# Fourier-mixing phase: spectrum tiles moved to a seven-slot ring, and PSUM banks reassigned for the last group's sequence DFT, the output projection and the following norm

A Trainium2 kernel in raw Bass, reviewed for correctness before it was run.

## The reference

~~~python
import jax, jax.numpy as jnp
from jax import lax
import numpy as np
D_MODEL = 1024
BATCH = 1
SEQ = 512
DEPTH = 2
GRID_W = 64
CTX_LEN = 256
N_MIXERS = 3
N_MOD = 9
D_FF = 2816
EPS = 1e-6
N_FOURIER_GROUPS = 4
D_CONV = D_MODEL
CONV_K = 31
N_HEADS = 16
HEAD_DIM = D_MODEL // N_HEADS
WIN_R = 8
WIN_C = 16
Q_BLOCK_C = 16
K_BAND_C = 32
N_COL_BLOCKS = GRID_W // Q_BLOCK_C
NEG_INF = -1e30
N_LAYERS_A = len(range(0, DEPTH, N_MIXERS))
N_LAYERS_B = len(range(1, DEPTH, N_MIXERS))
N_LAYERS_C = len(range(2, DEPTH, N_MIXERS))
kernel_name = "hybrid_fnet_conformer_natten_prefix_dit"
def rms_norm(x):
    xf = x.astype(jnp.float32)
    return (xf * lax.rsqrt(jnp.mean(xf * xf, axis=-1, keepdims=True) + EPS)).astype(x.dtype)
def head_rms_norm(t, gain):
    tf = t.astype(jnp.float32)
    return (tf * lax.rsqrt(jnp.mean(tf * tf, axis=-1, keepdims=True) + EPS)).astype(t.dtype) * gain
def modulate(h, shift, scale):
    return h * (1 + scale) + shift
def swiglu(h, w_in, w_out):
    g, u = jnp.split(h @ w_in, 2, axis=-1)
    return (jax.nn.silu(g) * u) @ w_out
def fourier_mix(h, w_out, b_out):
    b, l, d = h.shape
    hg = h.astype(jnp.float32).reshape(b, l, N_FOURIER_GROUPS, d // N_FOURIER_GROUPS)
    f = jnp.fft.fft2(hg, axes=(1, 3), norm="ortho").real
    return f.reshape(b, l, d).astype(h.dtype) @ w_out + b_out
def conformer_conv(h, w_in, b_in, w_dw, b_dw, ln_g, ln_b, w_out, b_out):
    a, g = jnp.split(h @ w_in + b_in, 2, axis=-1)
    u = a * jax.nn.sigmoid(g)
    u = lax.conv_general_dilated(
        u, w_dw[:, None, :], window_strides=(1,),
        padding=[(CONV_K // 2, CONV_K // 2)],
        dimension_numbers=("NWC", "WIO", "NWC"),
        feature_group_count=D_CONV) + b_dw
    uf = u.astype(jnp.float32)
    mu = jnp.mean(uf, axis=-1, keepdims=True)
    var = jnp.mean(jnp.square(uf - mu), axis=-1, keepdims=True)
    u = ((uf - mu) * lax.rsqrt(var + EPS)).astype(u.dtype) * ln_g + ln_b
    return jax.nn.silu(u) @ w_out + b_out
def neighbourhood_attention(a, ac, w_qkv, q_gain, k_gain, rpb, w_o, ctx_out):
    b, l, d = a.shape
    rows = l // GRID_W
    kr = min(WIN_R, rows)
    n_lat = kr * K_BAND_C
    scale = HEAD_DIM ** -0.5
    H, hd, ncb, qbc, kbc = N_HEADS, HEAD_DIM, N_COL_BLOCKS, Q_BLOCK_C, K_BAND_C
    q, k, v = jnp.split(a @ w_qkv, 3, axis=-1)
    q = head_rms_norm(q.reshape(b, l, H, hd), q_gain)
    k = head_rms_norm(k.reshape(b, l, H, hd), k_gain)
    v = v.reshape(b, l, H, hd)
    qc_, kc, vc = jnp.split(ac @ w_qkv, 3, axis=-1)
    n_ctx = ac.shape[1]
    kc = head_rms_norm(kc.reshape(b, n_ctx, H, hd), k_gain)
    vc = vc.reshape(b, n_ctx, H, hd)
    jb = np.arange(ncb)
    band0 = np.clip(jb * qbc - WIN_C // 2, 0, GRID_W - kbc)
    band_cols = band0[:, None] + np.arange(kbc)
    q_cols = jb[:, None] * qbc + np.arange(qbc)
    win0 = np.clip(q_cols - WIN_C // 2, 0, GRID_W - WIN_C)
    kcol = band_cols[:, None, None, :]
    w0 = win0[:, :, None, None]
    col_ok = np.broadcast_to((kcol >= w0) & (kcol < w0 + WIN_C), (ncb, qbc, kr, kbc)).reshape(ncb, qbc, n_lat)
    dc_idx = np.broadcast_to(np.clip(kcol - q_cols[:, :, None, None] + WIN_C - 1, 0, 2 * WIN_C - 2),
                             (ncb, qbc, kr, kbc))
    q_grid = q.reshape(b, rows, ncb, qbc, H, hd)
    k_grid = k.reshape(b, rows, GRID_W, H, hd)
    v_grid = v.reshape(b, rows, GRID_W, H, hd)
    def row_block(r):
        rs = jnp.clip(r - kr // 2, 0, rows - kr)
        q_r = lax.dynamic_index_in_dim(q_grid, r, axis=1, keepdims=False)
        def band(t):
            t = lax.dynamic_slice_in_dim(t, rs, kr, axis=1)[:, :, band_cols]
            return jnp.moveaxis(t, 2, 1).reshape(b, ncb, n_lat, H, hd)
        k_r, v_r = band(k_grid), band(v_grid)
        dr_idx = (rs - r + WIN_R - 1) + jnp.arange(kr)
        bias = rpb[:, dr_idx[None, None, :, None], dc_idx].reshape(H, ncb, qbc, n_lat).astype(jnp.float32)
        s_lat = jnp.einsum('bjqhd,bjnhd->bhjqn', q_r, k_r).astype(jnp.float32) * scale + bias
        s_lat = jnp.where(col_ok, s_lat, NEG_INF)
        s_ctx = jnp.einsum('bjqhd,bchd->bhjqc', q_r, kc).astype(jnp.float32) * scale
        p = jax.nn.softmax(jnp.concatenate([s_lat, s_ctx], axis=-1), axis=-1).astype(v.dtype)
        return (jnp.einsum('bhjqn,bjnhd->bjqhd', p[..., :n_lat], v_r)
                + jnp.einsum('bhjqc,bchd->bjqhd', p[..., n_lat:], vc))
    o = lax.map(row_block, jnp.arange(rows))
    y = jnp.moveaxis(o, 0, 1).reshape(b, l, d) @ w_o
    y_ctx = None
    if ctx_out:
        qc = head_rms_norm(qc_.reshape(b, n_ctx, H, hd), q_gain)
        s = jnp.einsum('bqhd,bkhd->bhqk', qc, kc).astype(jnp.float32) * scale
        pc = jax.nn.softmax(s, axis=-1).astype(vc.dtype)
        y_ctx = jnp.einsum('bhqk,bkhd->bqhd', pc, vc).reshape(b, n_ctx, d) @ w_o
    return y, y_ctx
def setup_inputs(seed: int = 0) -> dict:
    key = jax.random.key(seed)
    ks = jax.random.split(key, 24)
    D = D_MODEL
    def nrm(k, shape, s):
        return jax.random.normal(k, shape, jnp.float32) * s
    return {
        "x": nrm(ks[0], (BATCH, SEQ, D), 1.0),
        "c": nrm(ks[1], (BATCH, D), 1.0),
        "ctx": nrm(ks[2], (BATCH, CTX_LEN, D), 1.0),
        "c_ctx": nrm(ks[3], (D,), 1.0),
        "w_mod": nrm(ks[4], (DEPTH, D, N_MOD * D), 0.5 * D ** -0.5),
        "b_mod": nrm(ks[5], (DEPTH, N_MOD * D), 0.02),
        "w_ff_in": nrm(ks[6], (DEPTH, 2, D, 2 * D_FF), D ** -0.5),
        "w_ff_out": nrm(ks[7], (DEPTH, 2, D_FF, D), D_FF ** -0.5),
        "fnet_w_out": nrm(ks[8], (N_LAYERS_A, D, D), D ** -0.5),
        "fnet_b_out": nrm(ks[9], (N_LAYERS_A, D), 0.02),
        "conv_w_in": nrm(ks[10], (N_LAYERS_B, D, 2 * D_CONV), D ** -0.5),
        "conv_b_in": nrm(ks[11], (N_LAYERS_B, 2 * D_CONV), 0.02),
        "conv_w_dw": nrm(ks[12], (N_LAYERS_B, CONV_K, D_CONV), CONV_K ** -0.5),
        "conv_b_dw": nrm(ks[13], (N_LAYERS_B, D_CONV), 0.02),
        "conv_ln_g": 1.0 + nrm(ks[14], (N_LAYERS_B, D_CONV), 0.02),
        "conv_ln_b": nrm(ks[15], (N_LAYERS_B, D_CONV), 0.02),
        "conv_w_out": nrm(ks[16], (N_LAYERS_B, D_CONV, D), D_CONV ** -0.5),
        "conv_b_out": nrm(ks[17], (N_LAYERS_B, D), 0.02),
        "na_w_qkv": nrm(ks[18], (N_LAYERS_C, D, 3 * D), D ** -0.5),
        "na_q_gain": 1.0 + nrm(ks[19], (N_LAYERS_C, HEAD_DIM), 0.02),
        "na_k_gain": 1.0 + nrm(ks[20], (N_LAYERS_C, HEAD_DIM), 0.02),
        "na_rpb": nrm(ks[21], (N_LAYERS_C, N_HEADS, 2 * WIN_R - 1, 2 * WIN_C - 1), 0.1),
        "na_w_o": nrm(ks[22], (N_LAYERS_C, D, D), D ** -0.5),
    }
def reference(x, c, ctx, c_ctx, w_mod, b_mod, w_ff_in, w_ff_out, fnet_w_out, fnet_b_out,
              conv_w_in, conv_b_in, conv_w_dw, conv_b_dw, conv_ln_g, conv_ln_b, conv_w_out, conv_b_out,
              na_w_qkv, na_q_gain, na_k_gain, na_rpb, na_w_o):
    silu_c = jax.nn.silu(c)
    silu_cc = jax.nn.silu(c_ctx)
    h, hc = x, ctx
    for i in range(DEPTH):
        kind = i % N_MIXERS
        slot = i // N_MIXERS
        ctx_post = i < DEPTH - 1
        ctx_pre = ctx_post or kind == 2
        m = jnp.split((silu_c @ w_mod[i] + b_mod[i])[:, None, :], N_MOD, axis=-1)
        mc = jnp.split((silu_cc @ w_mod[i] + b_mod[i])[None, None, :], N_MOD, axis=-1)
        h = h + 0.5 * m[2] * swiglu(modulate(rms_norm(h), m[0], m[1]), w_ff_in[i, 0], w_ff_out[i, 0])
        if ctx_pre:
            hc = hc + 0.5 * mc[2] * swiglu(modulate(rms_norm(hc), mc[0], mc[1]), w_ff_in[i, 0], w_ff_out[i, 0])
        a = modulate(rms_norm(h), m[3], m[4])
        yc = None
        if kind == 0:
            y = fourier_mix(a, fnet_w_out[slot], fnet_b_out[slot])
            if ctx_post:
                yc = fourier_mix(modulate(rms_norm(hc), mc[3], mc[4]), fnet_w_out[slot], fnet_b_out[slot])
        elif kind == 1:
            cp = (conv_w_in[slot], conv_b_in[slot], conv_w_dw[slot], conv_b_dw[slot],
                  conv_ln_g[slot], conv_ln_b[slot], conv_w_out[slot], conv_b_out[slot])
            y = conformer_conv(a, *cp)
            if ctx_post:
                yc = conformer_conv(modulate(rms_norm(hc), mc[3], mc[4]), *cp)
        else:
            ac = modulate(rms_norm(hc), mc[3], mc[4])
            y, yc = neighbourhood_attention(a, ac, na_w_qkv[slot], na_q_gain[slot], na_k_gain[slot],
                                            na_rpb[slot], na_w_o[slot], ctx_post)
        h = h + m[5] * y
        if ctx_post:
            hc = hc + mc[5] * yc
        h = h + 0.5 * m[8] * swiglu(modulate(rms_norm(h), m[6], m[7]), w_ff_in[i, 1], w_ff_out[i, 1])
        if ctx_post:
            hc = hc + 0.5 * mc[8] * swiglu(modulate(rms_norm(hc), mc[6], mc[7]), w_ff_in[i, 1], w_ff_out[i, 1])
    return h
_drawn_inputs = setup_inputs
def setup_inputs(seed=0):
    import zlib
    import numpy as np
    out = dict(_drawn_inputs(seed))
    spreads = {}
    factors = {'fnet_b_out': 8.0,
     'conv_b_in': 8.0,
     'conv_b_dw': 8.0,
     'conv_ln_g': 8.0,
     'conv_ln_b': 8.0,
     'conv_b_out': 8.0}
    for name, (base, spread) in spreads.items():
        noise = np.random.default_rng([zlib.crc32(name.encode()), seed]).standard_normal(out[name].shape)
        drawn = base * np.exp(spread * noise) if base else spread * noise
        out[name] = __import__('jax').numpy.asarray(drawn.astype(out[name].dtype))
    for name, factor in factors.items():
        out[name] = (out[name] * factor).astype(out[name].dtype)
    return out
~~~

## The kernel before

This version passed the check below.

Parts that the change does not touch are left out, as marked.

~~~python
from contextlib import ExitStack
import numpy as np
import concourse.bass as bass
from concourse import mybir
F32 = mybir.dt.float32
F32R = mybir.dt.float32r
ALU = mybir.AluOpType
ACT = mybir.ActivationFunctionType
P = 128
EPS = 1e-6
N_GROUPS = 4
def hybrid_backbone(nc, x, c, w_mod, b_mod, w_ff_in, w_ff_out, fnet_w_out, fnet_b_out, conv_w_in,
                    conv_b_in, conv_w_dw, conv_b_dw, conv_ln_g, conv_ln_b, conv_w_out, conv_b_out,
                    dft_pair, out):
    T = x.shape[1]
    D = x.shape[2]
    KD = D // P
    TC = T // P
    FF = w_ff_out.shape[2]
    NI = FF // (2 * P)
    TAPS = conv_w_dw.shape[1]
    HALO = TAPS // 2
    NV = 9
    MU = 512
    UC = MU // P
    NMU = NV * D // MU
    GW = D // N_GROUPS
    assert T == 512 and D == 1024 and FF == NI * 2 * P and NI % 2 == 1 and GW == 2 * P
    HEAD = 4
    ROWS = 2 * NMU
    HEAD_ROW = ROWS - HEAD
    FF_UNIT0 = [HEAD, HEAD + NI + 1, HEAD + 2 * (NI + 1), None]
    UNIT_STEPS = [NI - 1, NI - 1, 2 * NMU - FF_UNIT0[2] - 2]
    LOOP_STEPS = [4, 4, 2, 4]
    assert NI == 11 and UNIT_STEPS[2] == 6
    NE = 6
    SIGMOID_EARLY = 3
    SPLIT = [(NE, 11)] * (KD - 2) + [(10, 9), (15, 6)]
    PE_TAPS = [list(range(e)) for e, _ in SPLIT]
    POOL_TAPS = [list(range(e, e + p)) for e, p in SPLIT]
    DVE_TAPS = [list(range(e + p, TAPS)) for e, p in SPLIT]
    assert sum(e - NE for e, _ in SPLIT) <= 13
    def before(ch, taps, less=0):
        return sum(len(t) - less for t in taps[:ch])
    TERMS = 4
    FFA, FNET, FFB, FFC, CONV, FFD = range(6)
    FF_PHASE = [FFA, FFB, FFC, FFD]
    seen = [0, 0, 0]
    def place(b, n=1):
        seen[b] += n
        return b, seen[b] - n
    UP, DOWN, DOWN_LAST, FIRST = {}, {}, {}, {}
    WO_UNITS = {}
    x_, y_, z_ = 0, 1, 2
    FIRST[FFA] = [place(x_), place(y_)]
    for ph, f in ((FFA, 0), (FNET, None), (FFB, 1), (FFC, 2), (CONV, None), (FFD, 3)):
        nxt = ph + 1
        if f is not None:
# ... lines 59 to 63 left out
            if ph != FFD:
                FIRST[nxt] = [place(x_), place(y_)]
        elif ph == FNET:
            WO_UNITS[ph] = [place(z_), place(x_), place(y_), place(z_)]
            FIRST[nxt] = [place(x_), place(y_)]
        else:
            CONV_UNITS = FIRST[ph] + [place((x_, y_, z_)[ch % 3]) for ch in range(2, KD)]
            WO_UNITS[ph] = [place(z_), place(x_), place(y_), place(z_)]
            FIRST[nxt] = [place(x_), place(y_)]
    PAIR = {FFA: 0, FNET: NI, FFB: NI + 3, FFC: 2 * NI + 3, CONV: 3 * NI + 3, FFD: 3 * NI + 9}
    TAIL = {FFA: 0, FFB: NI, FFC: 2 * NI, FFD: 3 * NI}
    HB = {"x": 0, FFA: KD}
    PROJ = [(o, None) for o in range(KD - 2)] + [(o, hf) for hf in range(2) for o in (KD - 2, KD - 1)]
# ... lines 77 to 79 left out
    HN = [1, 2, 3, 4, 6]
    NORM_MOD = [4, 4, 6, 6, 7]
    NORM_FF = {1: 0, 3: 1, 4: 2}
    NORM_PROJ = {2: FNET, 6: CONV}
    HALF_ADDS = KD - 2
    HT = T // 2
    HALF = [slice(0, HT), slice(HT, T)]
    def last_round_h(f):
        return HB[FF_PHASE[f]] + KD * (NI - 1)
    def h_ready(n, hf, o):
        if n in NORM_FF:
            return last_round_h(NORM_FF[n]) + KD * hf + o + 1
        first = HB[NORM_PROJ[n]]
        return first + o + 1 if o < KD - 2 else first + KD - 2 + 2 * hf + (o - KD + 2) + 1
    MOD_CALLS = [(0, 2, 0), (2, 4, HEAD), (4, NI + 3, HEAD + 2), (NI + 3, NI + 5, NI + 5),
                 (NI + 5, 2 * NI + 4, NI + 7), (2 * NI + 4, 2 * NMU - 2, 2 * NI + 6)]
    MOD_T_BANK = [0, 6, 0, 6, 0, 0]
    HC = GW // 2 + 1
    NK = T // 2 + 2
    SEQ = [(0, 1), (1, 1), (0, 0), (1, 0)]
    GATE_MOD = [3, 5, 6, 7]
    ADDS = KD - 1
    WO_ORDER = [4 * q + j + 2 * dd for q in range(2) for j in range(2) for dd in range(2)]
    IN_ORDER = list(range(KD))
    OUT_ORDER = [(2 * hf + t, half) for hf in range(2) for half in range(2) for t in range(2)]
    OUT_BY_ACT = [0, 1, 2, 3, 5, 7]
    ctx = ExitStack()
    with ctx:
        def sb(name, shape, dt=F32):
            return ctx.enter_context(nc.sbuf_tensor(name, shape, dt))
        def sem(name):
            return ctx.enter_context(nc.semaphore(name))
        h = sb("h", [P, KD, T])
        a_hi = sb("a_hi", [P, KD, T], F32R)
        a_lo = sb("a_lo", [P, KD, T], F32R)
        p_hi = sb("p_hi", [P, 2, 2, T], F32R)
        p_lo = sb("p_lo", [P, 2, 2, T], F32R)
        w_hi = [sb(f"w_hi{b}", [P, 16, P], F32R) for b in range(3)]
        w_lo = [sb(f"w_lo{b}", [P, 16, P], F32R) for b in range(3)]
        raw_pair = [sb(f"raw_pair{s}", [P, 16, 2, P]) for s in range(2)]
        raw_down = sb("raw_down", [P, 16, P])
# ... lines 121 to 136 left out
        mod = sb("mod", [P, 2, NV * KD])
        bmod = sb("bmod", [P, 2, NV * KD])
        vecs = sb("vecs", [P, 64])
        wdw = sb("wdw", [P, KD, TAPS])
        silu_c = sb("silu_c", [P, KD])
        half_gate = sb("half_gate", [P, 4, KD])
        mix_bias = sb("mix_bias", [P, 2, KD])
        tok_std = sb("tok_std", [P, TC])
        tok_rstd = sb("tok_rstd", [P, TC])
        eps_col = sb("eps_col", [P, 1])
        table_dummy = sb("table_dummy", [P, 1])
        vec_rows = tmp_c[0:64, 1, 0:P]
        bmod_rows = tmp_c[0:NV * KD, 0, 0:2 * P].rearrange("k (l p) -> k l p", l=2)
        wdw_rows = raw_down[0:TAPS, 0:KD]
        y_conv = raw_mod[:].rearrange("p a b n -> p (a b) n")
        y_hi = p_hi[:].rearrange("p a b n -> p (a b) n")
        y_lo = p_lo[:].rearrange("p a b n -> p (a b) n")
        extra_taps = [tmp_b[:].rearrange("p a n -> p (a n)")[:, m * P:(m + 1) * P] for m in range(8)]
        extra_taps += [mod_acc[:, m * P:(m + 1) * P] for m in range(4)] + [tap_last[:]]
        pool_acc = tmp_c
        pool_term = raw_down[:].rearrange("p a n -> p (a n)").rearrange("p (s n) -> p s n", s=TERMS)
        diag = tmp_b[:, 0].rearrange("p (t n) -> p t n", t=TC)
        x_rows = raw_mod[:].rearrange("p a b n -> p (a b n)").rearrange("p (t d) -> p t d", t=TC)
        out_rows = [raw_pair[s][:].rearrange("p a b n -> p (a b n)").rearrange("p (t d) -> p t d", t=TC)
                    for s in range(2)]
        slot_rows = [raw_pair[s][:].rearrange("p a b n -> p (a b n)").rearrange("p (k n) -> p k n", k=KD)
                     for s in range(2)]
        head_rows = [slot_rows[1], slot_rows[1], slot_rows[0], raw_mod[:].rearrange("p a b n -> p (a b) n")]
        C_COL, B_IN, B_DW, LN_G, LN_B, B_OUT, B_FNET = 0, 8, 24, 32, 40, 48, 56
        ps = [ctx.enter_context(nc.psum_tensor(f"bank{b}", [P, 512], F32)) for b in range(8)]
        TOK_BANK, RSTD_BANK, MEAN_BANK, MOD_BANK, Y_SUM_BANK = 4, 5, 6, 7, 7
        HEAD_BANK = {2: 2, 3: 3}
        HALF_BANK = {1: (3, 5), 2: (4, 5), 3: (3, 5), 4: (3, 5), 6: (4, 5)}
        def tok_bank(n, hf):
            return ps[HALF_BANK[n][hf]][:, 0:2]
        def half_tmp(k):
            return (tmp_b if k % 4 < 2 else tmp_c)[:, k % 2]
        def rstd_bank(n, hf):
            return ps[HALF_BANK[n][hf]][:, HT:T]
        q_rows = tmp_a
        f_rows = tmp_b
        FT = HC * 2
        table_tile = [w[b][:].rearrange("p a n -> p (a n)") for w in (w_hi, w_lo) for b in (FIRST[FNET][0][0],
                                                                                       FIRST[FNET][1][0])]
        def channel_table(part, kk):
            return table_tile[2 * part][:, kk * FT:(kk + 1) * FT]
        def sequence_table(part, t, s):
            tile = table_tile[2 * part + (1 if t < TC - 1 else 0)]
            first = t * 2 * NK if t < TC - 1 else 2 * FT
            return tile[:, first + s * NK:first + (s + 1) * NK]
        s_c_in = sem("c_loaded")
        s_vec_in = sem("vec_loaded")
        s_x_in = sem("x_loaded")
        s_head_in = [sem(f"head_half_loaded{n}") for n in range(2 * HEAD)]
        s_pair_in = [sem(f"pair_loaded{s}") for s in range(2)]
        s_down_in = sem("down_loaded")
        s_mod_in = [sem(f"mod_half_loaded{n}") for n in range(2)]
        s_out = sem("out_stored")
# ... lines 195 to 241 left out
        s_spec = sem("spectrum_ready")
        s_y_hi = sem("y_hi_ready")
        s_y = sem("y_ready")
        s_seq = sem("sequence_dft_ready")
        s_q = sem("sine_part_copied")
        s_fold = sem("f_folded")
        s_f_hi = sem("f_hi_ready")
        s_f = sem("f_ready")
# ... lines 250 to 264 left out
        def up_weights(f):
            return w_ff_in[f // 2, f % 2].rearrange("(k p) n -> p k n", p=P)
        def down_weights(f):
            return w_ff_out[f // 2, f % 2].rearrange("(j p) n -> p j n", p=P)
        def tap_matrix(ch, j):
            extra = [len(t) - NE for t in PE_TAPS]
            if j < extra[ch]:
                return extra_taps[sum(extra[:ch]) + j]
            return tap_mats[:, ch % 2, j - extra[ch]]
        def layer_unit(unit):
            return unit // NMU, unit % NMU
        @block.sync
        def _(sp):
# ... lines 278 to 296 left out
            def mod_unit(layer, col):
                v = w_mod[layer].rearrange("(k p) n -> p k n", p=P)
                return [v[:, 4 * half:4 * half + 4, bass.ds(col, MU)] for half in range(2)]
            def mod_loads(unit, layer, col):
                for half, src in enumerate(mod_unit(layer, col)):
# ... lines 302 to 392 left out
            for n, (t, half) in enumerate(OUT_ORDER):
                sp.wait_ge(s_out_row, n + 1)
                sp.dma_start(out[0, t * P:(t + 1) * P, half * 512:(half + 1) * 512],
                             out_rows[0][:, t, half * 512:(half + 1) * 512]).then_inc(s_out, 16)
            sp.wait_ge(s_out, 16 * 2 * TC)
        @block.gpsimd
        def _(pool):
# ... lines 400 to 450 left out
        def _(act):
            def pair_hi(unit, pair, j):
                b = unit[0]
                act.wait_ge(s_pair_in[pair % 2], 32 * (pair // 2 + 1))
                act.activation(w_hi[b][:], raw_pair[pair % 2][:, :, j, :], ACT.Copy).then_inc(s_w_hi[b], 1)
            def down_hi(b, loads):
                act.wait_ge(s_down_in, loads)
                act.activation(w_hi[b][:], raw_down[:], ACT.Copy).then_inc(s_w_hi[b], 1)
            def mod_hi(unit, sum_before=False):
                act.wait_ge(s_mod_mac, unit * 8 + 8)
                if sum_before:
                    act.wait_ge(s_mod_sum, unit)
                act.activation(mod_acc_hi[:], mod_acc[:], ACT.Copy).then_inc(s_mod_hi, 1)
            def squares(n, src, after=()):
                q = n // 5
# ... lines 466 to 493 left out
            def half_square(n, hf, o):
# ... lines 495 to 497 left out
                if o >= 2:
                    act.wait_ge(s_half_add[hf], HALF_ADDS * r + max(o - 2, 1))
                act.activation(tmp_a[:, o % 2, hs], h[:, d, hs], ACT.Square).then_inc(s_half_sq[hf], 1)
            def half_std(n, hf):
                act.wait_ge(s_half_tok[hf], HN.index(n) + 1)
# ... lines 503 to 509 left out
            def ff_norm(n, layer, v, next_hi_unit, among=None):
# ... lines 511 to 523 left out
                if among is None:
# ... lines 525 to 527 left out
                    for k in range(KD):
                        half_hi(n, 1, k, layer, v)
                    return
                half_std(n, 1)
                for hf in range(2):
                    act.wait_ge(s_half_rb[hf], 1)
                    act.activation(sq_sum[:, HALF[hf]], rstd_bank(n, hf), ACT.Copy).then_inc(s_rstd_copy, 1)
                for k in range(4):
                    half_hi(n, 1, k, layer, v)
# ... lines 537 to 569 left out
            def product_hi(f, i, ch, par):
                act.wait_ge(s_prod, i * 2 + (2 * NI * f + ch + 1))
                act.activation(p_hi[:, par, ch], tmp_b[:, ch], ACT.Copy).then_inc(s_p_hi, 1)
            def next_hi(f, i, ch, par):
                pair = PAIR[FF_PHASE[f]] + par + 1
                act.wait_ge(s_pair_in[pair % 2], (i - par) * 16 + 32 * (pair // 2 + 1))
                b = UP[f][ch][0]
                act.activation(w_hi[b][:], raw_pair[pair % 2][:, :, ch, :], ACT.Copy).then_inc(s_w_hi[b], 1)
            def ff_step(f, i, par, unit, last_step, next_unit):
                if not isinstance(i, int) or i > 0:
# ... lines 580 to 592 left out
                if not last_step:
                    next_hi(f, i, 1, par)
                elif next_unit is not None:
                    pair_hi(next_unit[0], next_unit[1], 0)
            def feed_forward(f, next_unit):
# ... lines 598 to 621 left out
                act.dma_start(vec_rows[col:col + n, :], v[0].rearrange("(k p) -> k p", p=P)).then_inc(s_vec_in, 16)
            act.dma_start(bmod_rows, b_mod.rearrange("l (k p) -> k l p", p=P)).then_inc(s_vec_in, 16)
            act.dma_start(wdw_rows, conv_w_dw[0].rearrange("t (k p) -> t k p", p=P)).then_inc(s_vec_in, 16)
            act.wait_ge(s_c_t, 1)
            act.activation(silu_c[:], ps[MOD_BANK][:, C_COL:C_COL + KD], ACT.Silu).then_inc(s_silu_c, 1)
            squares(0, h, [(KD - 1, lambda: mod_hi(0))])
            mod_hi(1)
            pair_hi(FIRST[FFA][0], 0, 0)
            act.wait_ge(s_mod, 2)
            modulated(0, ACT.Identity, mod[:, 0, KD:2 * KD], mod[:, 0, 0:KD],
                      [(4, lambda: pair_hi(FIRST[FFA][1], 0, 1))])
            feed_forward(0, (FIRST[FNET][0], PAIR[FNET]))
            def spectrum_hi(g):
                for t in range(TC):
                    act.wait_ge(s_spec, TC * g + t + 1)
                    if g > 0:
                        act.wait_ge(s_seq, TC * (g - 1) + t + 1)
                    act.activation(y_hi[:, t, 0:FT], ps[t][:, 0:FT], ACT.Copy).then_inc(s_y_hi, 1)
            ff_norm(1, 0, 3, lambda: pair_hi(FIRST[FNET][1], PAIR[FNET], 1), spectrum_hi)
            for g in range(N_GROUPS):
                act.wait_ge(s_seq, TC * (g + 1))
                for cc in range(2):
                    if g > 0:
                        act.wait_ge(s_fold, 2 * g - 1 + cc)
                    act.activation(q_rows[:, cc, 0:NK], ps[4 + cc][:, 0:NK], ACT.Copy).then_inc(s_q, 1)
                for cc in range(2):
                    act.wait_ge(s_fold, 2 * g + cc + 1)
                    act.activation(a_hi[:, 2 * g + cc], f_rows[:, cc], ACT.Copy).then_inc(s_f_hi, 1)
                if g == 0:
                    pair_hi(WO_UNITS[FNET][0], PAIR[FNET] + 1, 0)
                if g + 2 < N_GROUPS:
                    spectrum_hi(g + 2)
            pair_hi(WO_UNITS[FNET][1], PAIR[FNET] + 1, 1)
            pair_hi(WO_UNITS[FNET][2], PAIR[FNET] + 2, 0)
            act.wait_ge(s_take, HB[FNET] + 2)
            pair_hi(WO_UNITS[FNET][3], PAIR[FNET] + 2, 1)
            act.wait_ge(s_take, HB[FNET] + 4)
            pair_hi(FIRST[FFB][0], PAIR[FFB], 0)
            project_norm(2, 0, 6, lambda: pair_hi(FIRST[FFB][1], PAIR[FFB], 1))
            feed_forward(1, (FIRST[FFC][0], PAIR[FFC]))
# ... lines 662 to 711 left out
            for n, (t, half) in enumerate(OUT_ORDER):
                if n in OUT_BY_ACT:
# ... lines 714 to 716 left out
                    act.activation(out_rows[0][:, t, half * 512:(half + 1) * 512],
                                   ps[n % 4][:], ACT.Copy).then_inc(s_out_row, 1)
        @block.vector
        def _(dve):
            def pair_lo(unit, pair, j):
                b, use = unit
                dve.wait_ge(s_w_hi[b], use + 1)
                dve.tensor_tensor(w_lo[b][:], raw_pair[pair % 2][:, :, j, :], w_hi[b][:].bitcast(F32),
                                  ALU.subtract).then_inc(s_w[b], 1)
            def down_lo(unit):
                b, use = unit
                dve.wait_ge(s_w_hi[b], use + 1)
                dve.tensor_tensor(w_lo[b][:], raw_down[:], w_hi[b][:].bitcast(F32),
                                  ALU.subtract).then_inc(s_w[b], 1)
            def mod_mac(unit, half_ready, rows):
# ... lines 732 to 748 left out
            def mod_half_ready(loads):
                def ready(half):
                    dve.wait_ge(s_mod_in[half], loads)
                return ready
            def ring_rows(k):
                return raw_mod[:, k // 4, k % 4]
            def mod_row(unit):
                dve.wait_ge(s_mod_sum, unit + 1)
# ... lines 757 to 818 left out
            def half_normed(n, hf, k, layer, v):
# ... lines 820 to 828 left out
                dve.scalar_tensor_tensor(out=half_tmp(k)[:, hs], in0=h[:, k, hs],
                                         scalar=mod[:, layer, (v + 1) * KD + k:(v + 1) * KD + k + 1],
                                         in1=sq_sum[:, hs] if copied else rstd_bank(n, hf), op0=ALU.mult, op1=ALU.mult).then_inc(s_half_t[hf], 1)
            def half_lo(n, hf, k, layer, v):
                hs = HALF[hf]
# ... lines 834 to 844 left out
            def ff_norm(n, layer, v, call, next_lo_unit, among=None):
# ... lines 846 to 861 left out
                if among is None:
# ... lines 863 to 869 left out
                    half_chunks(n, 1, range(KD), layer, v)
                    return
                half_lo(n, 0, 3, layer, v)
                half_rstd(n, 1)
# ... lines 874 to 886 left out
            def product_lo(f, i, ch, par):
                dve.wait_ge(s_p_hi, i * 2 + (2 * NI * f + ch + 1))
                dve.tensor_tensor(p_lo[:, par, ch], tmp_b[:, ch], p_hi[:, par, ch].bitcast(F32),
                                  ALU.subtract).then_inc(s_p, 1)
            def flush(f, done, d):
# ... lines 892 to 894 left out
            def flush_half(f, hf, d):
                hs = HALF[hf]
                dve.wait_ge(s_take, last_round_h(f) + KD * hf + d + 1)
                dve.scalar_tensor_tensor(out=h[:, d, hs], in0=ps[4 + d % 4][:, hs], scalar=half_gate[:, f, d:d + 1],
                                         in1=h[:, d, hs], op0=ALU.mult, op1=ALU.add).then_inc(s_h, 1)
            def next_lo(f, i, ch, par):
                b, use = UP[f][ch]
                pair_lo((b, i + (use + 1)), PAIR[FF_PHASE[f]] + par + 1, ch)
            def ff_step(f, i, par, unit, last_step, next_unit, after_down):
# ... lines 904 to 922 left out
                if not last_step:
                    next_lo(f, i, 1, par)
                elif next_unit is not None:
                    pair_lo(next_unit[0], next_unit[1], 0)
            def feed_forward(f, next_unit):
# ... lines 928 to 952 left out
                def step(i, par, with_unit, after_down=None):
                    ff_step(f, i, par, i + (u0 - 1) if with_unit else None, isinstance(i, int) and i == NI - 1,
                            next_unit, after_down)
                step(1, 1, f < 3, gate_columns)
                with dve.Fori(0, LOOP_STEPS[f]) as r:
                    for odd in range(2):
                        step(r * 2 + (2 + odd), odd, f < 3)
                for i in range(2 + 2 * LOOP_STEPS[f], NI):
                    step(i, i % 2, f < 3 and i <= UNIT_STEPS[f])
            def project(n, layer, v, after, first_lo_unit):
                ph = NORM_PROJ[n]
                def update(e):
                    o, hf = PROJ[e]
                    d, hs = WO_ORDER[o], slice(0, T) if hf is None else HALF[hf]
                    dve.wait_ge(s_take, HB[ph] + e + 1)
                    dve.scalar_tensor_tensor(out=h[:, d, hs], in0=ps[o % 4][:, hs],
                                             scalar=mod[:, layer, 5 * KD + d:5 * KD + d + 1], in1=h[:, d, hs],
                                             op0=ALU.mult, op1=ALU.add).then_inc(s_h, 1)
                for o in range(KD - 2):
                    update(o)
                    for at, work in after:
                        if at == o:
                            work()
                update(6)
                first_lo_unit()
                update(7)
                update(8)
                half_rstd(n, 0)
                for k in range(3):
                    half_normed(n, 0, k, layer, v)
                    if k > 0:
# ... lines 984 to 1033 left out
            V = NV * KD
            bm = ps[6][:, 64:64 + 2 * V].rearrange("p (l v k) -> p l v k", l=2, v=NV)
            bmv = bmod[:].rearrange("p l (v k) -> p l v k", v=NV)
            for v in range(NV):
                dve.tensor_scalar(bmv[:, :, v], bm[:, :, v], 1.0 if v % 3 == 1 else 0.0, None,
                                  ALU.add).then_inc(s_vec, 1)
            dve.tensor_copy(wdw[:], ps[6][:, 256:512].rearrange("p (k t) -> p k t", k=KD)[:, :, 0:TAPS]).then_inc(
                s_vec, 1)
            dve.wait_ge(s_vec, NV + 2)
            pair_lo(FIRST[FFA][0], 0, 0)
            mod_columns(0)
            normed(0, h, [(4, lambda: pair_lo(FIRST[FFA][1], 0, 1))])
            feed_forward(0, (FIRST[FNET][0], PAIR[FNET]))
            def spectrum_lo(g):
                for t in range(TC):
                    dve.wait_ge(s_y_hi, TC * g + t + 1)
                    dve.tensor_tensor(y_lo[:, t, 0:FT], ps[t][:, 0:FT], y_hi[:, t, 0:FT].bitcast(F32),
                                      ALU.subtract).then_inc(s_y, 1)
            ff_norm(1, 0, 3, 2, lambda: pair_lo(FIRST[FNET][1], PAIR[FNET], 1), spectrum_lo)
            for g in range(N_GROUPS):
                for cc in range(2):
                    q = 2 * g + cc
                    dve.wait_ge(s_q, q + 1)
                    if g > 0:
                        dve.wait_ge(s_f, q - 1)
                    ahead, back = (ALU.subtract, ALU.add) if cc == 0 else (ALU.add, ALU.subtract)
                    cos, sin = ps[6 + cc], q_rows[:, cc]
                    dve.tensor_tensor(f_rows[:, cc, 0:T // 2 + 1], cos[:, 0:T // 2 + 1], sin[:, 0:T // 2 + 1], ahead)
                    dve.tensor_tensor(f_rows[:, cc, T - 1:T // 2:-1], cos[:, 1:T // 2], sin[:, 1:T // 2],
                                      back).then_inc(s_fold, 1)
                for cc in range(2):
                    dve.wait_ge(s_f_hi, 2 * g + cc + 1)
                    dve.tensor_tensor(a_lo[:, 2 * g + cc], f_rows[:, cc], a_hi[:, 2 * g + cc].bitcast(F32),
                                      ALU.subtract).then_inc(s_f, 1)
                if g == 0:
                    pair_lo(WO_UNITS[FNET][0], PAIR[FNET] + 1, 0)
                if g + 2 < N_GROUPS:
                    spectrum_lo(g + 2)
                if g == 1:
                    add_mixer_bias(0, B_FNET)
            pair_lo(WO_UNITS[FNET][1], PAIR[FNET] + 1, 1)
            pair_lo(WO_UNITS[FNET][2], PAIR[FNET] + 2, 0)
# ... lines 1076 to 1083 left out
            for ch in range(KD + 1):
# ... lines 1085 to 1101 left out
                for j, tap in enumerate(DVE_TAPS[c1]):
# ... lines 1103 to 1107 left out
                    if j == 0:
                        dve.wait_ge(s_pe_tap, c1 + 1)
                    elif j == 1:
                        dve.wait_ge(s_pool_tap, before(c1 + 1, POOL_TAPS, 1))
                        acc = pool_acc[:, c1 % 2]
# ... lines 1113 to 1157 left out
        def _(pe):
            def product(bank, wh, wl, xh, xl, start, stop):
                pe.matmul(bank, wh, xh, start=start, stop=False, skip_group_check=True)
                pe.matmul(bank, wl, xh, start=False, stop=False, skip_group_check=True)
                return pe.matmul(bank, wh, xl, start=False, stop=stop, skip_group_check=True)
            def mod_sum(unit):
                pe.wait_ge(s_mod_split, unit + 1)
# ... lines 1165 to 1188 left out
            def spread_rstd(n):
                for t in range(TC):
                    pe.wait_ge(s_diag, TC * (n // 5) + t + 1)
                    ins = pe.matmul(ps[RSTD_BANK][:, t * P:(t + 1) * P], ones[:], diag[:, t], start=True,
                                    stop=True, skip_group_check=True)
# ... lines 1194 to 1212 left out
            def in_half(b, banks, n, hf, waits_a):
                hs, r = HALF[hf], HN.index(n)
                for k in range(KD):
                    if waits_a:
                        pe.wait_ge(s_half_hi[hf], KD * r + k + 1)
                    for s in range(2):
                        tile_hi, tile_lo = w_hi[b][:, s * KD + k], w_lo[b][:, s * KD + k]
                        pe.matmul(ps[banks + s][:, hs], tile_hi, a_hi[:, k, hs], start=k == 0, stop=False,
                                  skip_group_check=True)
                        pe.matmul(ps[banks + s][:, hs], tile_lo, a_hi[:, k, hs], start=False, stop=False,
                                  skip_group_check=True)
                    if waits_a:
                        pe.wait_ge(s_half_a[hf], KD * r + k + 1)
                    for s in range(2):
                        ins = pe.matmul(ps[banks + s][:, hs], w_hi[b][:, s * KD + k], a_lo[:, k, hs], start=False,
                                        stop=k == KD - 1, skip_group_check=True)
                    if waits_a and hf == 0 and k == 2:
                        half_sums(n, 1)
                    if waits_a and hf == 0 and k == 5:
                        half_spread(n, 1)
                return ins
            def first_two(units, n, done):
                for hf in range(2):
# ... lines 1236 to 1241 left out
            def in_chunk(b, banks, waits_a, done):
                for k in range(KD):
                    if waits_a:
                        pe.wait_ge(s_a_hi, k + 1)
                    for s in range(2):
                        tile_hi, tile_lo = w_hi[b][:, s * KD + k], w_lo[b][:, s * KD + k]
                        pe.matmul(ps[banks + s][:], tile_hi, a_hi[:, k], start=k == 0, stop=False,
                                  skip_group_check=True)
# ... lines 1250 to 1253 left out
                    for s in range(2):
                        ins = pe.matmul(ps[banks + s][:], w_hi[b][:, s * KD + k], a_lo[:, k], start=False,
                                        stop=k == KD - 1, skip_group_check=True)
                ins.then_inc(done, 1)
# ... lines 1258 to 1263 left out
            def down(f, done, par, unit):
# ... lines 1265 to 1267 left out
                for d in range(KD):
# ... lines 1269 to 1274 left out
                    for j in range(2):
                        ins = product(ps[4 + d % 4][:], w_hi[b][:, j * KD + d], w_lo[b][:, j * KD + d],
                                      p_hi[:, par, j], p_lo[:, par, j], j == 0, j == 1)
                    ins.then_inc(s_take, 1)
            def feed_forward(f, n):
# ... lines 1280 to 1314 left out
            def last_down(f, hf, ds):
                hs, b = HALF[hf], DOWN_LAST[f][0]
                for d in ds:
                    pe.wait_ge(s_h, last_round_h(f) + KD * hf + d - 3)
                    for j in range(2):
                        ins = product(ps[4 + d % 4][:, hs], w_hi[b][:, j * KD + d], w_lo[b][:, j * KD + d],
                                      p_hi[:, 0, j, hs], p_lo[:, 0, j, hs], j == 0, j == 1)
                    ins.then_inc(s_take, 1)
            def last_round(f, n):
# ... lines 1324 to 1328 left out
                last_down(f, 1, range(4, 6))
                half_spread(n, 0)
                last_down(f, 1, range(6, KD))
            def project(uses, order_waits, n):
                first = HB[NORM_PROJ[n]]
                for e, (o, hf) in enumerate(PROJ):
                    b, use = uses[o // 2]
                    hs, dd = slice(0, T) if hf is None else HALF[hf], o % 2
                    if dd == 0 and hf != 1:
                        pe.wait_ge(s_w[b], use + 1)
                    if o >= 4:
                        pe.wait_ge(s_h, first + (o - 3 if hf != 1 else e - 1))
                    for k in range(KD):
                        if o == 0:
                            pe.wait_ge(*order_waits(k))
                        ins = product(ps[o % 4][:, hs], w_hi[b][:, dd * KD + k], w_lo[b][:, dd * KD + k],
                                      a_hi[:, k, hs], a_lo[:, k, hs], k == 0, k == KD - 1)
                        if e == 8 and k == 3:
                            half_sums(n, 0)
                    ins.then_inc(s_take, 1)
                    if e == 8:
                        half_spread(n, 0)
            pe.wait_ge(s_const, 8)
            pe.wait_ge(s_c_in, 16)
            pe.transpose(ps[MOD_BANK][:, C_COL:C_COL + KD], vec_rows[C_COL:C_COL + KD],
                         ident[0:KD, 0:KD]).then_inc(s_c_t, 1)
            pe.wait_ge(s_x_in, 16 * TC)
            for d in range(KD):
                if d >= 4:
                    pe.wait_ge(s_h, d - 3)
                for t in range(TC):
                    ins = pe.transpose(ps[d % 4][:, t * P:(t + 1) * P], x_rows[:, t, d * P:(d + 1) * P], ident[:])
                ins.then_inc(s_take, 1)
# ... lines 1362 to 1368 left out
            V = NV * KD
# ... lines 1370 to 1384 left out
            def channel_dft(g):
                for t in range(TC):
                    if g > 0:
                        pe.wait_ge(s_y, TC * (g - 1) + t + 1)
                    if g == 0 and t == 2:
                        half_sums(1, 1)
                        half_spread(1, 1)
                    for k in range(2):
                        kk = 2 * g + k
                        if t % 2 == 0:
                            pe.wait_ge(s_half_a[t // 2], kk + 1)
                        tok = slice(t * P, (t + 1) * P)
                        ins = product(ps[t][:, 0:FT], a_hi[:, kk, tok], a_lo[:, kk, tok], channel_table(0, k),
                                      channel_table(1, k), k == 0, k == 1)
                    ins.then_inc(s_spec, 1)
            def sequence_dft(g):
                if g == 0:
                    pe.wait_ge(s_w[FIRST[FNET][1][0]], FIRST[FNET][1][1] + 1)
                else:
                    pe.wait_ge(s_fold, 2 * g)
                for t in range(TC):
                    pe.wait_ge(s_y, TC * g + t + 1)
                    for m, (cc, s) in enumerate(SEQ):
                        ch = slice(s * HC + cc, s * HC + cc + P)
                        ins = product(ps[4 + m][:, 0:NK], y_hi[:, t, ch], y_lo[:, t, ch], sequence_table(0, t, s),
                                      sequence_table(1, t, s), t == 0, t == TC - 1)
                    ins.then_inc(s_seq, 1)
            channel_dft(0)
            for g in range(N_GROUPS):
                if g + 1 < N_GROUPS:
                    channel_dft(g + 1)
                sequence_dft(g)
            project(WO_UNITS[FNET], lambda k: (s_f, k + 1), 2)
            feed_forward(1, 2)
            last_round(1, 3)
            feed_forward(2, 3)
            last_round(2, 4)
            def conv_taps(ch):
                pe.wait_ge(s_u, ch + 1)
                if ch >= 2:
# ... lines 1425 to 1431 left out
            for ch in range(KD):
                b, use = CONV_UNITS[ch]
                if ch == 0:
                    first_two(CONV_UNITS[0:2], 4, s_cgu)
                elif ch >= 2:
                    pe.wait_ge(s_w[b], use + 1)
                    pe.wait_ge(s_u, ch - 1)
# ... lines 1439 to 1463 left out
def dft_table(T, D):
    gw = D // N_GROUPS
    hc, nk = gw // 2 + 1, T // 2 + 2
    ang = 2 * np.pi * ((np.arange(gw)[:, None] * np.arange(hc)[None, :]) % gw) / gw
    chan = np.concatenate([np.cos(ang), np.sin(ang)], axis=1) / np.sqrt(gw)
    ang = 2 * np.pi * ((np.arange(T)[:, None] * np.arange(nk)[None, :]) % T) / T
    seq = np.concatenate([np.cos(ang), np.sin(ang)], axis=1) / np.sqrt(T)
    unit = np.zeros((2, P, 16 * P))
    rows = seq.reshape(T // P, P, 2 * nk)
# ... lines 1473 to 1477 left out
    pair = unit.reshape(2, P, 16, P).transpose(1, 2, 0, 3).reshape(P, -1)
    return pair.astype(np.float32)
def spectrum_order(D):
    order = np.arange(D).reshape(-1, P)
    order[1::2] = order[1::2, ::-1]
    return order.reshape(-1)
_INS = ["x", "c", "w_mod", "b_mod", "w_ff_in", "w_ff_out", "fnet_w_out", "fnet_b_out", "conv_w_in", "conv_b_in",
        "conv_w_dw", "conv_b_dw", "conv_ln_g", "conv_ln_b", "conv_w_out", "conv_b_out"]
def kernel(**inputs):
# ... lines 1487 to 1490 left out
    def give(name, a):
        arrays[name] = a
        args.append(nc.dram_tensor(name, a.shape, mybir.dt.from_np(a.dtype), kind="ExternalInput").ap())
# ... lines 1494 to 1500 left out
    args.append(nc.dram_tensor("out_h", shape, F32, kind="ExternalOutput").ap())
    hybrid_backbone(nc, *args)
    r = _run(nc, [arrays], core_ids=[0])
    return r.results[0]["out_h"]
~~~

## The change

The change loosens the coupling between the channel DFT, the sequence DFT and the folds in the FNet mixer. The split spectrum tiles move from four fixed rows per group to a ring of seven slots packed in `p_hi`/`p_lo`, so a new group's tiles need not wait for the same tile of the previous group. The last group's sequence DFT accumulates in banks 0 to 3, which the channel DFT has finished with, so it need not wait for the folds of the group before. The output projection then takes banks 4 to 7, and the norm after it takes its statistics banks from 3 and 5.

~~~diff
--- before.py
+++ after.py
@@ -148,10 +148,9 @@
         vec_rows = tmp_c[0:64, 1, 0:P]
         bmod_rows = tmp_c[0:NV * KD, 0, 0:2 * P].rearrange("k (l p) -> k l p", l=2)
         wdw_rows = raw_down[0:TAPS, 0:KD]
         y_conv = raw_mod[:].rearrange("p a b n -> p (a b) n")
-        y_hi = p_hi[:].rearrange("p a b n -> p (a b) n")
-        y_lo = p_lo[:].rearrange("p a b n -> p (a b) n")
+        y_flat = [p[:].rearrange("p a b n -> p (a b n)") for p in (p_hi, p_lo)]
         extra_taps = [tmp_b[:].rearrange("p a n -> p (a n)")[:, m * P:(m + 1) * P] for m in range(8)]
         extra_taps += [mod_acc[:, m * P:(m + 1) * P] for m in range(4)] + [tap_last[:]]
         pool_acc = tmp_c
         pool_term = raw_down[:].rearrange("p a n -> p (a n)").rearrange("p (s n) -> p s n", s=TERMS)
@@ -165,9 +164,10 @@
         C_COL, B_IN, B_DW, LN_G, LN_B, B_OUT, B_FNET = 0, 8, 24, 32, 40, 48, 56
         ps = [ctx.enter_context(nc.psum_tensor(f"bank{b}", [P, 512], F32)) for b in range(8)]
         TOK_BANK, RSTD_BANK, MEAN_BANK, MOD_BANK, Y_SUM_BANK = 4, 5, 6, 7, 7
         HEAD_BANK = {2: 2, 3: 3}
-        HALF_BANK = {1: (3, 5), 2: (4, 5), 3: (3, 5), 4: (3, 5), 6: (4, 5)}
+        PROJ_BANK = {2: 4, 6: 0}
+        HALF_BANK = {1: (3, 5), 2: (3, 5), 3: (3, 5), 4: (3, 5), 6: (4, 5)}
         def tok_bank(n, hf):
             return ps[HALF_BANK[n][hf]][:, 0:2]
         def half_tmp(k):
             return (tmp_b if k % 4 < 2 else tmp_c)[:, k % 2]
@@ -175,8 +175,15 @@
             return ps[HALF_BANK[n][hf]][:, HT:T]
         q_rows = tmp_a
         f_rows = tmp_b
         FT = HC * 2
+        Y_SLOTS = 7
+        assert Y_SLOTS * FT <= 4 * T
+        def y_tile(part, g, t):
+            slot = (TC * g + t) % Y_SLOTS
+            return y_flat[part][:, slot * FT:(slot + 1) * FT]
+        def fold_bank(g, m):
+            return ps[m if g == N_GROUPS - 1 else 4 + m]
         table_tile = [w[b][:].rearrange("p a n -> p (a n)") for w in (w_hi, w_lo) for b in (FIRST[FNET][0][0],
                                                                                        FIRST[FNET][1][0])]
         def channel_table(part, kk):
             return table_tile[2 * part][:, kk * FT:(kk + 1) * FT]
@@ -633,18 +640,18 @@
             feed_forward(0, (FIRST[FNET][0], PAIR[FNET]))
             def spectrum_hi(g):
                 for t in range(TC):
                     act.wait_ge(s_spec, TC * g + t + 1)
-                    if g > 0:
-                        act.wait_ge(s_seq, TC * (g - 1) + t + 1)
-                    act.activation(y_hi[:, t, 0:FT], ps[t][:, 0:FT], ACT.Copy).then_inc(s_y_hi, 1)
+                    if TC * g + t >= Y_SLOTS:
+                        act.wait_ge(s_seq, TC * g + t + 1 - Y_SLOTS)
+                    act.activation(y_tile(0, g, t), ps[t][:, 0:FT], ACT.Copy).then_inc(s_y_hi, 1)
             ff_norm(1, 0, 3, lambda: pair_hi(FIRST[FNET][1], PAIR[FNET], 1), spectrum_hi)
             for g in range(N_GROUPS):
                 act.wait_ge(s_seq, TC * (g + 1))
                 for cc in range(2):
                     if g > 0:
                         act.wait_ge(s_fold, 2 * g - 1 + cc)
-                    act.activation(q_rows[:, cc, 0:NK], ps[4 + cc][:, 0:NK], ACT.Copy).then_inc(s_q, 1)
+                    act.activation(q_rows[:, cc, 0:NK], fold_bank(g, cc)[:, 0:NK], ACT.Copy).then_inc(s_q, 1)
                 for cc in range(2):
                     act.wait_ge(s_fold, 2 * g + cc + 1)
                     act.activation(a_hi[:, 2 * g + cc], f_rows[:, cc], ACT.Copy).then_inc(s_f_hi, 1)
                 if g == 0:
@@ -964,9 +971,9 @@
                 def update(e):
                     o, hf = PROJ[e]
                     d, hs = WO_ORDER[o], slice(0, T) if hf is None else HALF[hf]
                     dve.wait_ge(s_take, HB[ph] + e + 1)
-                    dve.scalar_tensor_tensor(out=h[:, d, hs], in0=ps[o % 4][:, hs],
+                    dve.scalar_tensor_tensor(out=h[:, d, hs], in0=ps[PROJ_BANK[n] + o % 4][:, hs],
                                              scalar=mod[:, layer, 5 * KD + d:5 * KD + d + 1], in1=h[:, d, hs],
                                              op0=ALU.mult, op1=ALU.add).then_inc(s_h, 1)
                 for o in range(KD - 2):
                     update(o)
@@ -1046,9 +1053,9 @@
             feed_forward(0, (FIRST[FNET][0], PAIR[FNET]))
             def spectrum_lo(g):
                 for t in range(TC):
                     dve.wait_ge(s_y_hi, TC * g + t + 1)
-                    dve.tensor_tensor(y_lo[:, t, 0:FT], ps[t][:, 0:FT], y_hi[:, t, 0:FT].bitcast(F32),
+                    dve.tensor_tensor(y_tile(1, g, t), ps[t][:, 0:FT], y_tile(0, g, t).bitcast(F32),
                                       ALU.subtract).then_inc(s_y, 1)
             ff_norm(1, 0, 3, 2, lambda: pair_lo(FIRST[FNET][1], PAIR[FNET], 1), spectrum_lo)
             for g in range(N_GROUPS):
                 for cc in range(2):
@@ -1056,9 +1063,9 @@
                     dve.wait_ge(s_q, q + 1)
                     if g > 0:
                         dve.wait_ge(s_f, q - 1)
                     ahead, back = (ALU.subtract, ALU.add) if cc == 0 else (ALU.add, ALU.subtract)
-                    cos, sin = ps[6 + cc], q_rows[:, cc]
+                    cos, sin = fold_bank(g, 2 + cc), q_rows[:, cc]
                     dve.tensor_tensor(f_rows[:, cc, 0:T // 2 + 1], cos[:, 0:T // 2 + 1], sin[:, 0:T // 2 + 1], ahead)
                     dve.tensor_tensor(f_rows[:, cc, T - 1:T // 2:-1], cos[:, 1:T // 2], sin[:, 1:T // 2],
                                       back).then_inc(s_fold, 1)
                 for cc in range(2):
@@ -1340,9 +1347,9 @@
                         pe.wait_ge(s_h, first + (o - 3 if hf != 1 else e - 1))
                     for k in range(KD):
                         if o == 0:
                             pe.wait_ge(*order_waits(k))
-                        ins = product(ps[o % 4][:, hs], w_hi[b][:, dd * KD + k], w_lo[b][:, dd * KD + k],
+                        ins = product(ps[PROJ_BANK[n] + o % 4][:, hs], w_hi[b][:, dd * KD + k], w_lo[b][:, dd * KD + k],
                                       a_hi[:, k, hs], a_lo[:, k, hs], k == 0, k == KD - 1)
                         if e == 8 and k == 3:
                             half_sums(n, 0)
                     ins.then_inc(s_take, 1)
@@ -1399,15 +1406,18 @@
                     ins.then_inc(s_spec, 1)
             def sequence_dft(g):
                 if g == 0:
                     pe.wait_ge(s_w[FIRST[FNET][1][0]], FIRST[FNET][1][1] + 1)
+                elif g < N_GROUPS - 1:
+                    pe.wait_ge(s_fold, 2 * g)
                 else:
-                    pe.wait_ge(s_fold, 2 * g)
+                    pe.wait_ge(s_y, TC * N_GROUPS)
                 for t in range(TC):
                     pe.wait_ge(s_y, TC * g + t + 1)
                     for m, (cc, s) in enumerate(SEQ):
                         ch = slice(s * HC + cc, s * HC + cc + P)
-                        ins = product(ps[4 + m][:, 0:NK], y_hi[:, t, ch], y_lo[:, t, ch], sequence_table(0, t, s),
+                        ins = product(fold_bank(g, m)[:, 0:NK], y_tile(0, g, t)[:, ch], y_tile(1, g, t)[:, ch],
+                                      sequence_table(0, t, s),
                                       sequence_table(1, t, s), t == 0, t == TC - 1)
                     ins.then_inc(s_seq, 1)
             channel_dft(0)
             for g in range(N_GROUPS):
~~~

## The check

The check is the build for the chip, then a run in the instruction-level simulator with its race detector on. The run must end, and the outputs must be finite and agree with the reference within bounds. The ways it can end:

A. it passes
B. a data race: two accesses to the same memory (SBUF, PSUM or DRAM) that nothing orders, a PSUM bank conflict among them
C. a semaphore race: a wait that different increments can meet, or an increment or clear that is not ordered with a wait and can change what the wait sees
D. deadlock or hang: instructions wait on each other for ever, whether the build finds the cycle, the simulator stops, or the run times out
E. NaN or inf turns up in an output or on the way
F. wrong values: finite, but they differ from the reference by more than the check allows
G. a read of memory that was never written or still holds another tile's data, or an access out of bounds
H. the build refuses the kernel: no space, an operand or instruction that the hardware rules do not allow, or a check of the builder such as low-precision accumulation
I. the chip stops the program with an error

## The review, before the run

**Ring of y tiles.** Tile n = 4g+t sits in slot n % 7, and 7·258 = 1806 ≤ 2048 columns.
- ACT overwrites the slot of tile n−7 after `act.wait_ge(s_seq, TC * g + t + 1 - Y_SLOTS)`, which is s_seq ≥ n−6. `s_seq` rises once per tile on PE, so tile n−7 has been consumed.
- DVE's low part follows through `s_y_hi`. DVE's old read of the high part is covered by s_y → PE → s_seq.
- First use: tile 0 follows `s_spec`, which PE raises after the last `last_down` read of `p_hi`/`p_lo`. Safe.

**Deadlock.** The new `s_seq` waits are weaker than the old ones.
- `spectrum_hi(3)` at t=3 needs s_seq ≥ 9, the first tile of `sequence_dft(2)`. That needs s_fold ≥ 4 and s_y ≥ 9, and both come earlier in DVE's program.
- `pe.wait_ge(s_y, TC * N_GROUPS)` needs `spectrum_lo(3)`, which DVE runs at the end of its g=1 trip. `channel_dft(3)` precedes it on PE. No cycle.

**Banks 0–3 for group 3.** s_y ≥ 16 means every `y_lo` subtraction has read `ps[t]`, and each waited for ACT's copy. The sequence DFT may therefore overwrite these banks. ACT and DVE read them back through `fold_bank(3, ·)` after s_seq ≥ 16. Safe.

**Banks 4–7 for the projection.** This is the place that deserves the least trust. Group 2's sums lie in banks 4 to 7. ACT reads `fold_bank(2, 0)` = `ps[4]` in its g=2 trip, after s_seq ≥ 12. In the old code `sequence_dft(3)` waited for s_fold ≥ 6, so PE could not pass until those reads were over. That wait is now s_y ≥ 16.

Both `spectrum_hi(3)` and `spectrum_lo(3)` run at the end of the g=1 trip, before group 2's copy and fold. So s_y = 16 says nothing about group 2's reads.

PE then goes from `sequence_dft(3)` straight into `project`:
- For o=0 it waits on `s_w` of `WO_UNITS[FNET][0]`, which was split in the g=0 trip.
- It then runs `pe.wait_ge(*order_waits(k))`, which is s_f ≥ k+1.
- At k=0 that is s_f ≥ 1, which group 0 meets. At k=0..3 only groups 0 and 1 are implied.
- Only k=4 (s_f ≥ 5) implies group 2's copy from `ps[4]`.

The matmuls for k=0..3, the first with start set, write `ps[4 + 0]` with nothing ordering them after ACT's `q_rows` copy of `ps[4]` for g=2. That is an unordered write after read on one PSUM bank.

In time, the 48 matmuls of `sequence_dft(3)` almost surely cover the short ACT copy, so the values would come out right. A detector that follows semaphores still sees no path. The Trainium skill's PSUM page asks for semaphore guards by bank and quadrant for this kind of reuse.

Banks 5, 6 and 7 are safe. They are first written at o=1, 2 and 3, after o=0 has waited for s_f ≥ 8.

**Projection reuse.** The `s_h` waits keep their distance of four. At e=8 and e=9 they are first+7 and first+8, so the other half of bank 6 or 7 has been read. PE and DVE both use `PROJ_BANK[n] + o % 4`. Safe.

**HALF_BANK[2] = (3, 5).**
- Bank 3 is free of group 3's fold, since s_f ≥ 8 has been met by then. It is disjoint from the projection's banks.
- Bank 5's last projection read, `update(5)`, precedes the squares that `half_sums(2, 1)` needs.
- The up matmul into bank 3 follows the first unit's `s_half_a` waits, as already happens for n=3. Safe.

**Tables and weights.** `w_hi` table tiles are replaced only after s_seq ≥ 16. Unchanged.

**Shapes and numerics.** Offsets are multiples of 258 fp32 elements, operand widths are unchanged, and the product order is the same. No read of unwritten columns.

Chances: A 13%, B 80%, C 1%, D 1%, E 0.5%, F 2%, G 1%, H 1%, I 0.5%.

Forecast: B.

## The result

The version failed with a data race.

~~~text
PsumBankConflict: PSUM bank conflict (core 0): PE WRITE(bank4) and the earlier Activation READ(bank4) both use PSUM bank 4, partitions 0-31, and nothing orders them: the earlier instruction is Activation instruction #193 and engine PE is only synchronized with Activation instructions through #192. Two engines may not access one 2048-byte PSUM bank within the same 32-partition quadrant at the same time, reads included and whether or not their bytes overlap (here partitions 0-127 on Activation and 0-127 on PE): the bank is one single-ported RAM per partition and the hardware does not arbitrate. On trn2 the NEFF runs to completion and NRT reports TRAINIUM_NC_ERROR_TYPE_PSUM_COLLISION (NRT_EXEC_COMPLETED_WITH_ERR, code 1004), a colliding read can return corrupted data and a colliding Activation or DVE write is mostly dropped; measured for every pairing of a PE write, an Activation read or write and a DVE read or write in one block, clean across quadrants and across banks. Order the two with a semaphore wait, or put them on different banks. (neuron-cc's scheduler fences such pairs, in a pass concourse does not run; Tile serializes the accesses to each PSUM bank.)
Prior Instruction I-1414 : ACT Activation wait:S[f_folded]>=3 out=[dt.float32@tmp_a_set:[[1024, 128], [1, 258]]] in=[dt.float32@bank4_set:[[512, 128], [1, 258]], 0, 1, 0] func=ActivationFunctionType.Copy  update:S[sine_part_copied]++1
Current Instruction I-6719 :  PE Matmult wait:S[f_ready]>=1 out=[dt.float32@bank4_set:[[512, 128], [1, 512]]] in=[dt.float32r@a_hi_set:[[4096, 128], [1, 512]], dt.float32r@w_hi0_set:[[2048, 128], [1, 128]]] start_tensor_calc=True stop_tensor_calc=False tile_size=(128, 128) tile_position=(0, 0) 
~~~

## The repair

A later version passed the same check. Against the failing version:

~~~diff
--- before.py
+++ after.py
@@ -1418,18 +1418,19 @@
                         ins = product(fold_bank(g, m)[:, 0:NK], y_tile(0, g, t)[:, ch], y_tile(1, g, t)[:, ch],
                                       sequence_table(0, t, s),
                                       sequence_table(1, t, s), t == 0, t == TC - 1)
                     ins.then_inc(s_seq, 1)
             channel_dft(0)
             for g in range(N_GROUPS):
                 if g + 1 < N_GROUPS:
                     channel_dft(g + 1)
                 sequence_dft(g)
+            pe.wait_ge(s_fold, 2 * (N_GROUPS - 1))
             project(WO_UNITS[FNET], lambda k: (s_f, k + 1), 2)
             feed_forward(1, 2)
             last_round(1, 3)
             feed_forward(2, 3)
             last_round(2, 4)
             def conv_taps(ch):
                 pe.wait_ge(s_u, ch + 1)
                 if ch >= 2:
                     pe.wait_ge(s_merge, ch - 1)
~~~

## Why

The fault is a reuse of PSUM bank 4 that lost its ordering. Two parts of the change make it together: `PROJ_BANK = {2: 4, 6: 0}` moves the projection onto banks 4 to 7, and `sequence_dft(3)` no longer waits for the folds of group 2.

**The earlier access.** The message shows an ACT copy with `wait:S[f_folded]>=3`, reading 258 columns of bank 4. In ACT's loop the wait is `act.wait_ge(s_fold, 2 * g - 1 + cc)`. With cc in 0 and 1 and bank `fold_bank(g, cc)`, the value 3 comes only from g=2, cc=0. So it is the copy of `ps[4]` into `q_rows` for group 2.

**The later access.** The PE matmul carries `wait:S[f_ready]>=1` and writes all 512 columns of bank 4. That is `pe.wait_ge(*order_waits(k))` with k=0, in `project` at o=0, writing `ps[PROJ_BANK[n] + o % 4]` = `ps[4]`.

**What PE knows at that point.**
- `sequence_dft(3)` waited only for `pe.wait_ge(s_y, TC * N_GROUPS)`, that is s_y ≥ 16.
- DVE raises s_y to 16 at the end of `spectrum_lo(3)`, which follows ACT's `spectrum_hi(3)`.
- On both engines those calls stand in the g=1 trip, after group 1's own work on `f_rows`, because of `if g + 2 < N_GROUPS:`. ACT's copy of `ps[4]` for group 2 comes next in its program, at the start of the g=2 trip.
- s_f ≥ 1 is raised in group 0, so it adds nothing. `order_waits` first implies the copy at k=4, where s_f ≥ 5 is group 2's first `a_lo`.

This fits the tool's wording: PE is synchronized with ACT through #192, and the read is #193. That #192 is the last copy of `spectrum_hi(3)` is what the code suggests; the message does not name it.

The old code was covered because `sequence_dft(3)` itself ran `pe.wait_ge(s_fold, 2 * g)` with g=3, so s_fold ≥ 6 held before any projection matmul. The old projection also used banks 0 to 3.

**The repair.** One line, `pe.wait_ge(s_fold, 2 * (N_GROUPS - 1))`, puts s_fold ≥ 6 before `project`.
- The sixth increment is DVE's fold for g=2, cc=1. DVE ran it after `dve.wait_ge(s_q, q + 1)` with q=5, so s_q ≥ 6 and both ACT copies of group 2, from banks 4 and 5, are complete.
- DVE's own reads of `ps[6]` and `ps[7]` for group 2 are complete by then too.

So it is a cure: it supplies the missing path for bank 4, and it covers banks 5 to 7 as well. It is the old threshold moved later, so `sequence_dft(3)` may still start before group 2's folds end. It cannot block for ever: group 2's folds need s_seq ≥ 12, which PE raises in `sequence_dft(2)`, earlier in its program. The repaired version passed.

By the code, s_fold ≥ 5 would already order bank 4, and banks 5 to 7 are ordered by s_f ≥ 8 from o=0; not run.

The seven-slot ring, `y_tile`, the weaker `s_seq` waits and `HALF_BANK[2]` have nothing to do with it. They stand unchanged in the version that passed.

The evidence does not settle whether the values would have been wrong, since the detector stopped the run at the first projection matmul.

## On a chip

Harm on a chip is possible, though by the order of the code it looks unlikely. The Trainium skill's PSUM page says that a TensorE write and a ScalarE read that meet in one bank and quadrant raise a collision (status 1004) and can corrupt the read. By the code, however, ACT's 258-column copy is free to start when `sequence_dft(3)` starts, and 48 matmuls stand before the projection's first write, so only timing keeps them apart; nothing shown measures it.

## The review in hindsight

The review named the fault and its letter. The step that decided it was to ask what the new wait proves about the old readers of the banks that the projection takes over. It put this as "So s_y = 16 says nothing about group 2's reads", after placing `spectrum_hi(3)` and `spectrum_lo(3)` at the end of the g=1 trip.

It then followed the remaining waits with numbers: s_f ≥ 1 at k=0 belongs to group 0, and only s_f ≥ 5 at k=4 implies the copy from `ps[4]`. The tool reported exactly that pair, ACT's g=2, cc=0 copy against the k=0 matmul at o=0.

It also separated bank 4 from banks 5, 6 and 7, which the s_f ≥ 8 wait inside o=0 already covers. Its remark that the values would probably come out right did not lead it to forecast a pass, since the race detector follows semaphore order and not time.

The parts it closed as safe, the ring, banks 0 to 3 for group 3 and the norm's banks, are unchanged in the version that passed.

## What to carry to other kernels

When a wait is removed or weakened, list everything it ordered, including later instructions on the same engine that relied on it without a wait of their own. When work moves to other PSUM banks, find the last access to each new bank, read or write, on every other engine and follow a semaphore path from that access to the first write. A counter raised by work that an engine runs ahead, such as the next group's spectrum, proves nothing about reads that stand later in that engine's program.
